# A change to a kernel

A Trainium2 kernel in raw Bass. Each change is traced through the code before it is run; then its result is given, and at the end why.

## The inputs

From the reference program:

~~~python
D_MODEL = 1024
BATCH = 1
SEQ = 256
DEPTH = 1
SSD_INNER = D_MODEL
SSD_HEAD_DIM = 64
SSD_HEADS = SSD_INNER // SSD_HEAD_DIM
SSD_GROUPS = 4
SSD_STATE = 128
SSD_CHUNK = 128
SSD_CONV = 4
SSD_BC = SSD_GROUPS * SSD_STATE
SSD_CONV_CH = SSD_INNER + 2 * SSD_BC
DT_MIN = 0.001
DT_MAX = 0.1
ATT_HEAD_DIM = 64
ATT_HEADS = D_MODEL // 128
ATT_INNER = ATT_HEADS * ATT_HEAD_DIM
Q_BLOCK = 128
N_GROUPS = 4
EXPERTS_PER_GROUP = 4
N_EXPERTS = N_GROUPS * EXPERTS_PER_GROUP
TOP_K = 2
EXPERT_FF = D_MODEL // 2
IN_SIZES = (SSD_INNER, SSD_CONV_CH, SSD_HEADS, ATT_INNER, ATT_INNER, ATT_INNER, ATT_HEADS, D_MODEL, D_MODEL)
N_IN = sum(IN_SIZES)
N_MOD = 6
DEEPNORM_ALPHA = (2 * DEPTH) ** 0.25
DEEPNORM_BETA = (8 * DEPTH) ** -0.25
LN_EPS = 1e-5
DEPTH_2 = 2
HEAD_DIM = 64
ROPE_THETA = 10000.0
NORM_EPS = 1e-6
QUERY_BLOCK = 128
N_MEM = 256
SWA_HEADS = 8
SWA_KV_HEADS = 2
SWA_WINDOW = 128
NSA_HEADS = 8
NSA_KV_GROUPS = 2
NSA_CMP_BLOCK = 32
NSA_CMP_STRIDE = 16
NSA_SEL_BLOCK = 64
def setup_inputs(seed=0):
    out = dict(first_inputs(seed))
    for name, value in second_inputs(seed + 1).items():
        if name != "x":
            out[name + "_2"] = value
    return out
def setup_inputs(seed=0):
    import zlib
    import numpy as np
    out = dict(_drawn_inputs(seed))
    spreads = {}
    factors = {'b_mod': 3.553,
     'conv_b': 5.441,
     'd_skip': 3.688,
     'ssd_norm_w': 4.55,
     'b_router_group': 6.046,
     'b_router_expert': 8.0,
     'swa_sinks_2': 3.651,
     'nsa_pe_k_2': 8.0,
     'mla_q_norm_2': 3.851,
     'norm_xattn_2': 3.464}
    for name, (base, spread) in spreads.items():
        noise = np.random.default_rng([zlib.crc32(name.encode()), seed]).standard_normal(out[name].shape)
        drawn = base * np.exp(spread * noise) if base else spread * noise
        out[name] = jnp.asarray(drawn.astype(out[name].dtype))
    for name, factor in factors.items():
        out[name] = (out[name] * factor).astype(out[name].dtype)
    return out
~~~

## The kernel

This version passes the check below. Parts that the changes do not touch are left out, as marked.

~~~python
import itertools
from contextlib import ExitStack
import numpy as np
import concourse.bass as bass
from concourse import mybir
F32 = mybir.dt.float32
F32R = mybir.dt.float32r
I32 = mybir.dt.int32
ALU = mybir.AluOpType
ACT = mybir.ActivationFunctionType
AX_X = mybir.AxisListType.X
P = 128
SEQ = 256
TB = SEQ // P
D = 1024
KD = D // P
HALF = 512
# ... lines 18 to 20 left out
SSD_HEADS, SSD_P, SSD_GROUPS, SSD_N = 16, 64, 4, 128
# ... lines 22 to 29 left out
FF = D // 2
KF = FF // P
# ... lines 32 to 37 left out
LAYERS = 2
HEADS, HD = 8, 64
CMP_BLOCK, CMP_STRIDE = 32, 16
N_CMP = (SEQ - CMP_BLOCK) // CMP_STRIDE + 1
CMP = N_CMP + 1
# ... lines 43 to 53 left out
SLOT = KD * HALF
# ... lines 55 to 57 left out
    def __init__(self, ap, full, free, given=0):
        self.ap, self.full, self.free, self.given = ap, full, free, given
        self.start, self.per, self.uses, self.total = {}, {}, {}, given
# ... lines 61 to 73 left out
    def nth(self, part, name, rnd=0):
        return self.start[part] + rnd * self.per[part] + self.uses[part][rnd if part == "layer" else 0].index(name) + 1
class Steps:
    def __init__(self, eng, sem):
        self.eng, self.sem, self.base, self.n, self.rnd, self.per = eng, sem, 0, 0, 0, 0
    def begin(self, rnd, per):
        self.n, self.rnd, self.per = 0, rnd, per
    def done(self, ins):
        ins.then_inc(self.sem, 1)
        self.n += 1
    def settle(self):
        self.eng.wait_ge(self.sem, self.base + self.rnd * self.per + self.n)
# ... lines 86 to 89 left out
class Named:
    def __init__(self, sem, **parts):
        self.sem, self.parts, self.start, total = sem, {}, {}, 0
# ... lines 93 to 95 left out
        self.total = total
    def at(self, part, name, rnd=0):
        names = self.parts[part]
        if isinstance(names, tuple):
            return self.start[part] + rnd * len(names[0]) + names[rnd].index(name) + 1
        return self.start[part] + rnd * len(names) + names.index(name) + 1
# ... lines 102 to 112 left out
FOX_STEPS = [("fox", pp, qb) for pp in range(2) for qb in range(TB)]
SWA_STEPS = [("swa", pp, qb) for pp in range(2) for qb in range(TB)]
CMP_STEPS = [("cmp", 0, qb) for qb in range(TB)]
SEL_STEPS = [("sel", pp, qb) for pp in range(2) for qb in range(TB)]
WIN_STEPS = [("win", pp, qb) for pp in range(2) for qb in range(TB)]
MLA_STEPS = [("mla", pp, qb) for pp in range(2) for qb in range(TB)]
X_STEPS = [("x", pp, qb) for pp in range(2) for qb in range(TB)]
MIXER_STEPS = SWA_STEPS + SEL_STEPS + CMP_STEPS + WIN_STEPS + MLA_STEPS
LAYER_STEPS = MIXER_STEPS + X_STEPS
# ... lines 122 to 126 left out
    done = sum(GATE_PARTS_AT[:n])
# ... lines 128 to 135 left out
SPLIT_X = [f"{tag}{i}" for tag, n in (("mix", 4), ("oa", 2), ("ob", 2), ("oc", 2), ("mem", 4), ("mg", 4), ("hx", 4), ("ox", 2), ("hf", 4)) for i in range(n)]
# ... lines 137 to 140 left out
def step_tag(step):
    return f"{step[0]}{step[1]}{step[2]}"
def heads_of(step):
    return 2 if step[0] == "x" else 4
def keys_of(step):
    return SEQ if step[2] == 1 or step[0] == "x" else P
# ... lines 147 to 155 left out
    place, at, landed = {}, 0, [0] * SLOTS
# ... lines 157 to 167 left out
    return place
PLACE = place_chunks()
def down_order(l):
# ... lines 171 to 177 stand in the diff
            return ctx.enter_context(nc.sbuf_tensor(name, shape, dt))
        def sem(name):
            return ctx.enter_context(nc.semaphore(name))
# ... lines 181 to 187 left out
        ident = sb("ident", [P, P])
# ... lines 189 to 191 left out
        cmp_mask = sb("cmp_mask", [P, TB, CMP])
# ... lines 193 to 228 left out
        den = sb("den", [P, 4, HEADS])
        rden = sb("rden", [P, 2, HEADS])
        sink_neg = sb("sink_neg", [P, HEADS])
        sink_e = sb("sink_e", [P, 4, HEADS])
# ... lines 233 to 246 left out
        def view(at, *shape):
            n = int(np.prod(shape))
            assert at + n <= ARENA, (at, shape)
            v = arena[:, at:at + n]
            if len(shape) == 2:
                v = v.rearrange("p (a b) -> p a b", b=shape[1])
            elif len(shape) == 3:
                v = v.rearrange("p (a b c) -> p a b c", b=shape[1], c=shape[2])
            return v
        GATES_AT = 12 * D + CONV_TILES * (SEQ + CONV_K - 1) + TB * D
        at = 0
# ... lines 258 to 306 left out
        probs_t = view(at + 2048, 4, 2, P)
# ... lines 308 to 311 left out
        PW = C_G
        at = 0
        proj = view(at, TB, PW)
# ... lines 315 to 326 left out
        merged = view(at, TB, D)
        at += 2048
        kt = view(at, 8, SEQ)
        at += 2048
# ... lines 331 to 337 stand in the diff
        at += 1024
        lat = view(at, TB, MLA_Q + MLA_KV)
        new_v = view(at, TB, HALF)
        at += TB * (MLA_Q + MLA_KV)
# ... lines 342 to 345 left out
        cmp_v = view(at, HEADS, HD)
        at += HEADS * HD
        assert at <= S_AT, (at, S_AT)
        rope_tmp = view(S_AT, 1, 2048)
        kc_twice = view(S_AT + 2048, TB, HALF)
# ... lines 351 to 357 stand in the diff
        mem_t = view(S_AT, KD, SEQ)
        assert at <= ARENA, at
        QT_AT, LAT_AT = TB * PW + TB * 3 * D + 2816, TB * PW + TB * 3 * D + 2816 + 8192
# ... lines 361 to 382 left out
        ROT_AT, KT_AT = QT_AT - 2816, QT_AT + 2048
        o_low = {"a": view_r("oa_low", LAT_AT - 1024, KF, SEQ), "b": view_r("ob_low", SLOT, KF, SEQ), "c": view_r("oc_low", ROT_AT, KF, SEQ)}
        o_high = {"a": view_r("oa_high", ROT_AT + 1024, KF, SEQ), "b": view_r("ob_high", KT_AT, KF, SEQ), "c": view_r("oc_high", KT_AT + 1024, KF, SEQ)}
# ... lines 386 to 393 left out
        G0, G1 = bank("g0", 0, 1), bank("g1", 1, 1)
        S, PT = bank("s", 2, 2), bank("p", 4, 2)
        O, X = bank("o", 6, 1), bank("x", 7, 1)
# ... lines 397 to 447 left out
        x_high = Named(sem("x_high"), layer=(LAYERS, SPLIT_X))
# ... lines 449 to 470 left out
        rows = Named(sem("rows_ready"), first=(1, ["h_left", "h_right", "gy0", "gy1", "mg0", "mg1", "h2_0", "h2_1"]),
                     layer=(LAYERS, ["swa", "nsa", "twice", "lat", "mk", "blk", "hcv", "mla_v", "ob", "mem", "merged"]))
        masked = Named(sem("scores_masked"), first=(1, [step_tag(s) for s in FOX_STEPS]), layer=(LAYERS, [step_tag(s) for s in LAYER_STEPS]))
        probs = Named(sem("probs_ready"), first=(1, [step_tag(s) for s in FOX_STEPS]), layer=(LAYERS, [step_tag(s) for s in LAYER_STEPS]))
# ... lines 475 to 480 stand in the diff
        used = {}
        def chunk(eng, part, name, rnd=0):
            slot, count, per = PLACE[part, name]
# ... lines 484 to 489 left out
        def gate_number(name, q, rnd):
            return len(GATE_PARTS) * rnd + GATE_PARTS.index((name, q)) + 1
# ... lines 492 to 497 left out
        def _(pe):
            def claim(b, name, rnd=0):
                v = b.turn(name, rnd)
                if not (isinstance(v, int) and v == 0):
                    pe.wait_ge(b.free, v)
# ... lines 503 to 509 left out
            def turned(part, tag, n, rnd=0, first=None):
                for r in range(max(0, n - 2) if first is None else first, n):
                    b = (X, O)[r % 2]
                    pe.wait_ge(b.free, b.nth(part, f"{tag}{r}", rnd))
            def turn_rows(tag, pieces, rnd=0, size=P, ready={}, first=0):
                for r in range(2 * first, len(pieces), 2):
                    if r // 2 in ready:
                        pe.wait_ge(*ready[r // 2])
                    b = (X, O)[r // 2 % 2]
                    claim(b, f"{tag}{r // 2}", rnd)
                    for i, piece in enumerate(pieces[r:r + 2]):
                        for tb in range(TB):
                            ins = pe.transpose(b.ap[0:size, i * SEQ + tb * P:i * SEQ + (tb + 1) * P], piece(tb), ident[:, :])
                    ins.then_inc(b.full, 1)
# ... lines 524 to 567 left out
            def score_step(part, step, q, kk, rnd=0):
                kind, pp, qb = step
# ... lines 570 to 582 left out
            def turn_probs(part, step, rnd=0):
                tag, kbs = step_tag(step), keys_of(step) // P
# ... lines 585 to 592 left out
            def output_step(part, step, v, rnd=0, width=HD):
                tag, kbs = step_tag(step), keys_of(step) // P
                claim(O, tag, rnd)
                pe.wait_ge(PT.free, PT.nth(part, tag, rnd))
                for i in range(heads_of(step)):
                    for b in range(kbs):
                        ins = pe.matmul(O.ap[:, i * width:(i + 1) * width], probs_t[:, i, b, :], v(step, i, b),
                                        start=b == 0, stop=b == kbs - 1)
                ins.then_inc(O.full, 1)
# ... lines 602 to 683 left out
                pe.wait_ge(rows.sem, rows.at("first", ("h_left", "h_right")[half]))
# ... lines 685 to 709 left out
                pe.wait_ge(low_ready.sem, low_ready.at("first", "xbc0"))
# ... lines 711 to 724 left out
            pe.wait_ge(low_ready.sem, low_ready.at("first", "xbc0a"))
# ... lines 726 to 804 left out
                pe.wait_ge(rows.sem, rows.at("first", f"gy{tb}"))
                turn_block("gy", tb, lambda k: ssd_y[:, tb, k * P:(k + 1) * P])
            def mg_block(tb):
                pe.wait_ge(rows.sem, rows.at("first", f"mg{tb}"))
# ... lines 809 to 838 left out
                pe.wait_ge(rows.sem, rows.at("first", f"h2_{tb}"))
# ... lines 840 to 966 left out
                    pe.wait_ge(x_ready.sem, x_ready.at("layer", f"ffn{r // 2}", l - 1))
# ... lines 968 to 974 left out
            for l in range(LAYERS):
# ... lines 976 to 1002 left out
                pe.wait_ge(low_ready.sem, low_ready.at("layer", "g0a", l))
                w = keys(high_of("g0", l), KD, HALF), keys(ring_r[:, PLACE["layer", "g0"][0], :], KD, HALF)
                product_rows("layer", "g0", "g0", (mix_high, mix_low), w, KD, 0, HALF, l,
                             midway=lambda: pe.wait_ge(low_ready.sem, low_ready.at("layer", "g0", l)))
                pe.wait_ge(rows.sem, rows.at("layer", "lat", l))
# ... lines 1008 to 1018 left out
                pe.wait_ge(rows.sem, rows.at("layer", "twice", l))
                turn_rows("nsc", [pair(kc_twice, 0, i) for i in range(4)], l)
                pe.wait_ge(rows.sem, rows.at("layer", "swa", l))
# ... lines 1022 to 1037 left out
                def mixer_scores(n):
                    step = MIXER_STEPS[n]
                    kind, pp, qb = step
                    if kind == "cmp":
                        claim(S, step_tag(step), l)
                        for pr, f in itertools.product(range(4), range(2)):
                            ins = pe.matmul(S.ap[:, f * HALF + pr * CMP:f * HALF + (pr + 1) * CMP], kt[f * HD:(f + 1) * HD, 4 + pr, qb * P:(qb + 1) * P],
                                            cmp_k[f * HD:(f + 1) * HD, f * CMP:(f + 1) * CMP], start=True, stop=True)
                        ins.then_inc(S.full, 1)
                    elif kind in ("sel", "win"):
                        at_k = 2 + (kind == "win")
                        score_step("layer", step, qt[:, 4:8, :], kt[:, at_k:at_k + 1, :], l)
                    else:
                        score_step("layer", step, qt, kt, l)
                def mixer_turn(n):
                    step = MIXER_STEPS[n]
# ... lines 1054 to 1074 stand in the diff
                turn_rows("nsq", [pair(nsa_q, 0, i) for i in range(4)]
                          + [lambda tb: nsa_k[:, tb, 0:P], lambda tb: nsa_k[:, tb, P:2 * P]], l)
                mixer_scores(1)
                for n in range(len(MIXER_STEPS)):
# ... lines 1079 to 1081 left out
                    if n + 2 == len(SWA_STEPS):
                        turned("layer", "nsq", 3, l)
                    if n + 2 == FIRST_CMP:
                        turned("layer", "nsr", 2, l)
                        pe.wait_ge(X.free, X.nth("layer", "cmpkv", l))
                    if n + 2 == FIRST_MLA:
                        pe.wait_ge(rows.sem, rows.at("layer", "mla_v", l))
                        turn_rows("mq", [lambda tb, h=h: mla_q[:, tb, h * MLA_QK:(h + 1) * MLA_QK] for h in range(HEADS)], l, MLA_QK)
# ... lines 1090 to 1093 left out
                    if n == AT_CMPH:
                        w = ring[:, PLACE["layer", "cmp"][0], 0:2 * 16 * HD].rearrange("p (v j n) -> p v j n", v=2, j=16)
                        chunk(pe, "layer", "cmp", l)
                        pe.wait_ge(rows.sem, rows.at("layer", "blk", l))
                        claim(X, "cmph", l)
                        for v in range(2):
                            for j in range(16):
                                ins = pe.matmul(X.ap[0:HD, v * 2 * CMP:(v + 1) * 2 * CMP], w[:, v, j, :], cmp_blk[:, v, j, :], start=j == 0, stop=j == 15)
                        ins.then_inc(X.full, 1)
                        used["layer", "cmp"] = (X, "cmph")
                    if n == AT_CMPKV:
                        pe.wait_ge(rows.sem, rows.at("layer", "hcv", l))
                        claim(X, "cmpkv", l)
                        pe.matmul(X.ap[:, 0:2 * CMP], w2_k[:, :, :].rearrange("p a b -> p (a b)"),
                                  cmp_h[:, 2, :, :].rearrange("p g n -> p (g n)"), start=True, stop=True)
                        pe.matmul(X.ap[:, 64:64 + HD], cmp_hv[:, :, :, :].rearrange("p g h n -> p (g h n)"), w2_v[:, :], start=True, stop=True)\
                            .then_inc(X.full, 1)
                    if n == 0:
                        gate_part("g1", 0, [1])
# ... lines 1113 to 1124 stand in the diff
                    turn_rows("mg", [lambda tb, k=k: merged[:, tb, k * P:(k + 1) * P] for k in range(4 * r + 4)], l, first=2 * r)
                def query_half(r):
# ... lines 1127 to 1138 stand in the diff
                product_rows("layer", "brc", "brc1", (o_high["c"], o_low["c"]), w, KF, HALF, HALF, l)
                turned("layer", "mem", 4, l)
                def merged_ready():
                    pe.wait_ge(rows.sem, rows.at("layer", "merged", l))
# ... lines 1143 to 1145 left out
                turned("layer", "mg", 2, l, 0)
                product_rows("layer", "out0", "out0", (mg_high, h_low), split_chunk("out0", KD, HALF, l), KD, 0, HALF, l,
                             midway=lambda: turned("layer", "mg", 4, l))
# ... lines 1149 to 1169 left out
                queries(1, 0, KD).then_inc(G0.full, 1)
                queries(2, KD // 2, KD)
                pe.wait_ge(G0.free, G0.nth("layer", "xq", l))
                score_step("layer", X_STEPS[0], qt, kt, l)
                queries(3, 0, KD).then_inc(G1.full, 1)
# ... lines 1175 to 1180 left out
                pe.wait_ge(G1.free, G1.nth("layer", "xq", l))
                score_step("layer", X_STEPS[2], qt, kt, l)
                pe.wait_ge(G0.free, G0.nth("layer", "memv", l))
# ... lines 1184 to 1188 left out
                pe.wait_ge(O.free, O.nth("layer", step_tag(X_STEPS[1]), l))
# ... lines 1190 to 1208 left out
                pe.wait_ge(O.free, O.nth("layer", step_tag(X_STEPS[-1]), l))
# ... lines 1210 to 1239 left out
                pe.wait_ge(rstd_ready.sem, rstd_ready.at("layer", "ffn", l))
# ... lines 1241 to 1404 left out
            sync.wait_ge(rows.sem, rows.at("first", "h2_1"))
# ... lines 1406 to 1498 left out
                pool.wait_ge(var_ready.sem, var_ready.at("first", name))
# ... lines 1500 to 1508 left out
        def _(act):
# ... lines 1510 to 1528 left out
            def take(part, name, dst, func=ACT.Copy, scale=1.0, rnd=0, only=range(2)):
                for i in only:
# ... lines 1531 to 1533 left out
                    src = b.ap[:, 0:d.free_size()]
                    if len(d.shape) == 3:
                        src = src.rearrange("p (a n) -> p a n", n=d.shape[2])
                    elif len(d.shape) == 4:
                        src = src.rearrange("p (a b n) -> p a b n", b=d.shape[2], n=d.shape[3])
# ... lines 1539 to 1549 left out
            def turned_high(tag, tiles, dst, rnd, gains=None, start=0):
                for k in range(start, tiles):
                    b, i = (X, O)[k // 2 % 2], k % 2
                    if i == 0:
                        act.wait_ge(b.full, b.nth("layer", f"{tag}{k // 2}", rnd))
                    if gains is not None:
                        ins = act.activation(dst[:, k, :], b.ap[:, i * SEQ:(i + 1) * SEQ], ACT.Copy, scale=gains[:, k:k + 1])
                    elif i == 1:
                        ins = act.activation(dst[:, k - 1:k + 1, :], b.ap[:, :].rearrange("p (k n) -> p k n", n=SEQ), ACT.Copy)
                    if i == 1:
                        ins.then_inc(x_high.sem, 1)
# ... lines 1561 to 1719 left out
            for l in range(LAYERS):
                def done(tag):
                    b = banks_of("layer", tag)[1]
                    return b.full, b.nth("layer", tag, l)
# ... lines 1724 to 1732 left out
                    act.wait_ge(x_ready.sem, x_ready.at("layer", "ffn1", l - 1))
# ... lines 1734 to 1737 left out
                act.wait_ge(rstd_ready.sem, rstd_ready.at("layer", "mix", l))
# ... lines 1739 to 1760 left out
                act.wait_ge(var_ready.sem, var_ready.at("layer", "qn", l))
                square_rows("layer", "kvn", lambda tb: proj[:, tb, C_KV:C_KR], lambda tb: lat[:, tb, MLA_Q:], l)
                act.activation(branch_g[:, :, :], proj[:, :, C_BG:C_QA], ACT.Tanh, scale=0.5).then_inc(bg_tanhed, 1)
# ... lines 1764 to 1767 left out
                def make_gate_high(name, q):
                    slot, count, per = PLACE["layer", name]
                    act.wait_ge(landed[slot], count + l * per)
                    if name != "g1":
                        before = f"g{int(name[1:]) - 1}"
                        if q == KD // 2 - 1:
                            act.wait_ge(G1.full, G1.nth("layer", before, l))
                        else:
                            act.wait_ge(gate_used, (KD // 2 - 1) * (5 * l + int(name[1:]) - 2) + q + 1)
                    act.activation(gate_high_w[q], gate_piece(name, q, ring), ACT.Copy).then_inc(gate_high, 1)
# ... lines 1778 to 1780 left out
                for i in range(2):
                    for tb, b in enumerate(G):
# ... lines 1783 to 1786 left out
                        act.activation(new_v[:, tb, i * SEQ:(i + 1) * SEQ].rearrange("p (h d) -> p h d", d=HD), kv[:, :, HD:], ACT.Copy).then_inc(b.free, 1)
                        if i == 0:
                            if tb == 1:
                                act.wait_ge(rows.sem, rows.at("layer", "swa", l))
# ... lines 1791 to 1800 left out
                def mixer_exp(n):
# ... lines 1802 to 1805 left out
                    act.wait_ge(masked.sem, masked.at("layer", step_tag(step), l))
                    act.activation(scores[:, n % 2, 0, 0:P], scores[:, n % 2, 0, 0:P], ACT.Exp, scale=-1.0).then_inc(probs.sem, 1)
                mixer_exp(0)
                for n, step in enumerate(MIXER_STEPS):
                    if n + 1 < len(MIXER_STEPS):
                        mixer_exp(n + 1)
                    act.wait_ge(PT.full, PT.nth("layer", step_tag(step), l))
                    if step[0] == "cmp":
                        act.activation(probs_t[:, 0, 0, :], PT.ap[:, 0:P], ACT.Copy).then_inc(PT.free, 1)
# ... lines 1815 to 1821 left out
                    if n == AT_CMPH:
                        act.wait_ge(X.full, X.nth("layer", "cmph", l))
                        act.activation(cmp_h[:, 0:2].rearrange("p v g n -> p (v g n)"), X.ap[0:HD, 0:4 * CMP], ACT.Tanh, scale=0.5).then_inc(cmp_tanhed, 1)
# ... lines 1825 to 1828 left out
                    if n + 2 < len(MIXER_STEPS):
                        for part in gate_parts(n + 2):
                            make_gate_high(*part)
                    if n == FIRST_MLA:
                        act.wait_ge(rows.sem, rows.at("layer", "mla_v", l))
                        make_high("bra", l)
# ... lines 1835 to 1841 stand in the diff
                square_rows("layer", "mem", lambda tb: mem_rows[:, tb, :], lambda tb: mem_t[:, :, :].rearrange("p k n -> p (k n)")[:, tb * D:(tb + 1) * D], l)
                turned_high("mem", KD // 2, mem_high, l, g_col[:, G_MEM:])
                make_high("memk", l, done("brb1"))
                turned_high("mem", KD, mem_high, l, g_col[:, G_MEM:], KD // 2)
                make_high("out0", l, done("brc1"))
                for half in range(2):
                    take("layer", "memk", lambda j: kt[:, 2 * j:2 * j + 2, :], rnd=l, only=[half])
                    turned_high("mg", (half + 1) * KD // 2, mg_high, l, start=half * KD // 2)
                make_high("out1", l, done("memk"))
                make_high("xq", l, done("out0"))
                turned_high("hx", KD, hx_high, l, g_col[:, G_XATTN:])
# ... lines 1853 to 1858 left out
                act.wait_ge(squares.sem, squares.at("layer", "xattn", l))
# ... lines 1860 to 1870 left out
                if l + 1 == LAYERS:
                    act.dma_start(x_gain[:, :], t["norm_final_2"].rearrange("(a n) -> a n", a=1).broadcast_to([P, D])).then_inc(in_ln, 16)
                square_rows("layer", "ffn", lambda tb: x_rows[:, tb, :], lambda tb: h_rows[:, tb, :], l)
                act.wait_ge(X.full, X.nth("layer", "root", l))
                act.activation(root_row[:, 0, :], X.ap[:, 0:SEQ], ACT.Copy).then_inc(X.free, 1)
                def hidden_high(c):
                    act.wait_ge(G1.free, G1.nth("layer", f"gu{c}", l))
                    act.activation(ff_high[:, 2 * c:2 * c + 2, :], ff_t[:, 2 * c:2 * c + 2, :], ACT.Copy).then_inc(ff_high_ready, 1)
                for c in range(KFF // 2):
                    act.wait_ge(G0.free, G0.nth("layer", f"gu{c}", l))
# ... lines 1881 to 1893 left out
                act.wait_ge(x_ready.sem, x_ready.at("layer", f"ffn{tb}", LAYERS - 1))
                act.activation(h_rows[:, tb, :], x_rows[:, tb, :], ACT.Square, accum_out=square_sum[:, tb:tb + 1]).then_inc(squares.sem, 1)
        @block.vector
        def _(dve):
            st = Steps(dve, dve_steps)
            def over(v, n):
                return v.unsqueeze(2).broadcast_to([v.shape[0], v.shape[1], n])
            def across(v, n):
                return v.unsqueeze(1).broadcast_to([v.shape[0], n, v.shape[1]])
            def gain_turned(part, tag, tiles, dst, gains, rnd=0):
                for r in range((tiles + 1) // 2):
                    b, n = (X, O)[r % 2], min(2, tiles - 2 * r)
                    dve.wait_ge(b.full, b.nth(part, f"{tag}{r}", rnd))
                    dve.tensor_tensor(dst[:, 2 * r:2 * r + n, :], b.ap[:, 0:n * SEQ].rearrange("p (k n) -> p k n", n=SEQ),
                                      over(gains[:, 2 * r:2 * r + n], SEQ), ALU.mult).then_inc(b.free, 1)
            def turned_low(tag, tiles, dst, high, rnd, gains=None, start=0):
                for k in range(start, tiles):
                    b, i = (X, O)[k // 2 % 2], k % 2
                    if i == 0:
                        dve.wait_ge(x_high.sem, x_high.at("layer", f"{tag}{k // 2}", rnd))
                    if gains is not None:
                        ins = dve.scalar_tensor_tensor(dst[:, k, :], b.ap[:, i * SEQ:(i + 1) * SEQ], gains[:, k:k + 1],
                                                       high[:, k, :].bitcast(F32), ALU.mult, ALU.subtract)
                    elif i == 1:
                        ins = dve.tensor_tensor(dst[:, k - 1:k + 1, :], b.ap[:, :].rearrange("p (k n) -> p k n", n=SEQ),
                                                high[:, k - 1:k + 1, :].bitcast(F32), ALU.subtract)
                    if i == 1:
                        ins.then_inc(b.free, 1)
            def make_low(name, part="layer", rnd=0):
                n, slot = chunk_size(name), PLACE[part, name][0]
                dve.wait_ge(high_ready.sem, high_ready.at(part, *in_round(name, rnd)))
                dve.tensor_tensor(ring_r[:, slot, 0:n], ring[:, slot, 0:n], high_of(name, rnd)[:, 0:n].bitcast(F32), ALU.subtract).then_inc(low_ready.sem, 1)
# ... lines 1926 to 1950 left out
            def mask_step(part, step, rnd=0):
                kind, pp, qb = step
# ... lines 1953 to 1980 left out
            def finish_step(part, step, dst, rnd=0, gate=None, width=HD, first=False):
                tag = step_tag(step)
                n = masked.parts[part].index(tag)
                nh = heads_of(step)
                total, inv = den[:, n % 4, 0:nh], rden[:, n % 2, 0:nh]
                dve.wait_ge(probs.sem, probs.at(part, tag, rnd))
                if step[0] == "swa":
                    st.done(dve.tensor_tensor(total, total, sink_e[:, n % 4, 4:8], ALU.add))
                    st.settle()
                st.done(dve.reciprocal(inv, total))
                st.settle()
                if gate is not None:
                    inv4 = inv.rearrange("p (f r) -> p f r", f=2)
                    st.done(dve.tensor_tensor(inv4, inv4, gate, ALU.mult))
                    st.settle()
                dve.wait_ge(O.full, O.nth(part, tag, rnd))
                o4 = O.ap[:, 0:nh * width].rearrange("p (i d) -> p i d", d=width)
                if gate is None or first:
                    if len(dst.shape) == 4:
                        o4 = o4.rearrange("p (f r) d -> p f r d", f=2)
                        w = over(inv, width).rearrange("p (f r) d -> p f r d", f=2)
                    else:
                        w = over(inv, width)
                    dve.tensor_tensor(dst, o4, w, ALU.mult).then_inc(O.free, 1)
                    return None
                dve.tensor_tensor(o_tmp[:, :, :], o4, over(inv, width), ALU.mult).then_inc(O.free, 1)
                dve.wait_ge(O.free, O.nth(part, tag, rnd))
                return dve.tensor_tensor(dst, dst, o_tmp[:, :, :].rearrange("p (f r) d -> p f r d", f=2), ALU.add)
# ... lines 2009 to 2025 left out
            def crossed(o):
                return lambda s: o[:, s[2], :].rearrange("p (f a r d) -> p f a r d", f=2, a=2, d=HD)[:, :, s[1], :, :]
# ... lines 2028 to 2031 left out
            def add_modulation(i, ks=range(KD)):
# ... lines 2033 to 2037 left out
                w, total = keys(place, KD, HALF), mod_cols(i)
# ... lines 2039 to 2053 left out
            def take_modulation(i):
# ... lines 2055 to 2057 left out
                dst, src = mod_cols(i), b.ap[:, 0:HALF]
                if i // 2 == 4:
                    dst, src = by_group(dst), in_groups(src)
# ... lines 2061 to 2085 left out
                dve.wait_ge(rows.sem, rows.at("first", name))
# ... lines 2087 to 2095 left out
                dve.wait_ge(high_ready.sem, high_ready.at("first", name))
# ... lines 2097 to 2209 left out
            for pp, b in enumerate((S, PT)):
                sums = b.ap[:, :].rearrange("p (i n) -> p i n", n=SEQ)
# ... lines 2212 to 2236 left out
            for r in range(4):
# ... lines 2238 to 2240 left out
                src = b.ap[:, :].rearrange("p (h d) -> p h d", d=SSD_P)
# ... lines 2242 to 2266 left out
                dve.wait_ge(squares.sem, squares.at("first", f"gy{tb}"))
                dve.tensor_scalar(var_in[:, one_tb], square_sum[:, one_tb], 1.0 / D, LN_EPS, ALU.mult, ALU.add).then_inc(var_ready.sem, 1)
                dve.wait_ge(rstd_ready.sem, rstd_ready.at("first", f"gy{tb}"))
# ... lines 2270 to 2332 left out
                dve.wait_ge(rstd_ready.sem, rstd_ready.at("first", f"ln1_{tb}"))
# ... lines 2334 to 2342 left out
                dve.wait_ge(rstd_ready.sem, rstd_ready.at("first", f"h2_{tb}"))
# ... lines 2344 to 2541 left out
            for l in range(LAYERS):
                if l:
                    mix_low_half(l, 1)
                dve.wait_ge(squares.sem, squares.at("layer", "mix", l))
                dve.tensor_scalar(var_in[:, :], square_sum[:, :], 1.0 / D, RMS_EPS, ALU.mult, ALU.add).then_inc(var_ready.sem, 1)
                dve.wait_ge(rstd_ready.sem, rstd_ready.at("layer", "mix", l))
# ... lines 2548 to 2580 left out
                dve.wait_ge(rows.sem, rows.at("layer", "swa", l))
                rope([(by_head(nsa_q[:, tb, :]), by_head(proj[:, tb, C_BQ:C_KC]), tb) for tb in range(TB)]
                     + [(by_head(nsa_k[:, tb, 0:P]), by_head(proj[:, tb, C_KS:C_VS]), tb) for tb in range(TB)]
                     + [(by_head(nsa_k[:, tb, P:]), by_head(proj[:, tb, C_KW:C_VW]), tb) for tb in range(TB)], hh, cos64, sin64).then_inc(rows.sem, 1)
# ... lines 2585 to 2587 left out
                ins.then_inc(rows.sem, 1)
                for half, name in enumerate(("g0a", "g0")):
                    slot, part = PLACE["layer", "g0"][0], slice(half * SLOT // 2, (half + 1) * SLOT // 2)
                    dve.wait_ge(high_ready.sem, high_ready.at("layer", name, l))
                    dve.tensor_tensor(ring_r[:, slot, part], ring[:, slot, part], high_of("g0", l)[:, part].bitcast(F32), ALU.subtract).then_inc(low_ready.sem, 1)
                st.done(rms_rows("layer", "qn", MLA_Q, RMS_EPS, lambda tb: proj[:, tb, C_QA:C_KV], lambda tb: lat[:, tb, 0:MLA_Q], l))
                rms_rows("layer", "kvn", MLA_KV, RMS_EPS, lambda tb: proj[:, tb, C_KV:C_KR], lambda tb: lat[:, tb, MLA_Q:], l).then_inc(rows.sem, 1)
# ... lines 2595 to 2597 left out
                def make_gate_low(name, q):
                    dve.wait_ge(gate_high, gate_number(name, q, l))
                    dve.tensor_tensor(gate_piece(name, q, ring_r), gate_piece(name, q, ring), gate_high_w[q].bitcast(F32), ALU.subtract).then_inc(gate_low, 1)
# ... lines 2601 to 2606 left out
                dve.wait_ge(rows.sem, rows.at("layer", "nsa", l))
# ... lines 2608 to 2619 left out
                ins.then_inc(rows.sem, 1)
                def make_blocks():
# ... lines 2622 to 2624 left out
                    for v in range(2):
                        for half in range(2):
                            lanes = slice(HD * half, HD * half + HD)
                            for hi in range(2):
                                src = kc_t[lanes, v, :, 16 * hi:16 * hi + SEQ].rearrange("p g (n j a) -> p j g n a", j=8, a=2)[:, :, :, :, half]
# ... lines 2630 to 2634 left out
                    ins.then_inc(rows.sem, 1)
                def gate_blocks():
                    dve.wait_ge(cmp_tanhed, l + 1)
                    dve.scalar_tensor_tensor(cmp_h[:, 2:4].rearrange("p v g n -> p (v g n)"), cmp_h[:, 0:2].rearrange("p v g n -> p (v g n)"), 1.0,
                                             X.ap[0:HD, 0:4 * CMP], ALU.add, ALU.mult).then_inc(X.free, 1)
                    dve.wait_ge(X.free, X.nth("layer", "cmph", l))
                    dve.tensor_copy(cmp_hv[:, :, :, :], cmp_h[:, 3].unsqueeze(2).broadcast_to([HD, 2, HEADS // 2, CMP])).then_inc(rows.sem, 1)
                def take_blocks():
                    dve.wait_ge(X.full, X.nth("layer", "cmpkv", l))
                    st.done(dve.tensor_copy(cmp_k[:, :], X.ap[:, 0:2 * CMP]))
                    dve.tensor_tensor(cmp_v[:, :, :], across(X.ap[:, 64:64 + HD], HEADS), over(head_of[:, :], HD), ALU.mult).then_inc(X.free, 1)
                def block_scores(n):
                    return scores[:, n % 2, 0, 0:P].rearrange("p (h n) -> p h n", n=CMP)
                def mask_blocks(n, step):
# ... lines 2649 to 2662 left out
                    dve.tensor_tensor(s8, s8, over(neg_max[:, n % 2, :], CMP), ALU.subtract).then_inc(masked.sem, 1)
                def total_blocks(n, step):
                    dve.wait_ge(probs.sem, probs.at("layer", step_tag(step), l))
                    st.done(dve.tensor_reduce(den[:, n % 4, :], block_scores(n), AX_X, ALU.add))
                    st.settle()
                    st.done(dve.tensor_scalar(den[:, n % 4, :], den[:, n % 4, :], 0.5, None, ALU.max))
                    st.settle()
                    st.done(dve.reciprocal(rden[:, n % 2, :], den[:, n % 4, :]))
                    st.settle()
# ... lines 2672 to 2684 stand in the diff
                    step = MIXER_STEPS[n]
                    if step[0] == "cmp":
                        mask_blocks(n, step)
                    else:
# ... lines 2689 to 2714 stand in the diff
                    if n + 2 < len(MIXER_STEPS):
                        for part in gate_parts(n + 2):
                            make_gate_low(*part)
                    if n == 3:
                        for r, b in ((1, O), (2, X)):
                            dve.wait_ge(b.free, b.nth("layer", f"nsq{r}", l))
                        dve.tensor_copy(mla_v, new_v).then_inc(rows.sem, 1)
# ... lines 2722 to 2724 left out
                        gate_blocks()
                    if n == AT_CMPKV:
                        take_blocks()
# ... lines 2728 to 2734 stand in the diff
                        for tb, b in enumerate(banks_of("layer", f"br{name}{half}")):
                            m = merged[:, tb, half * HALF:(half + 1) * HALF]
                            g = gate_t[:, tb, j * D + half * HALF:j * D + (half + 1) * HALF]
# ... lines 2738 to 2746 left out
                    if j == 0:
                        make_low("brc", rnd=l)
                        rms_rows("layer", "mem", D, RMS_EPS, lambda tb: mem_rows[:, tb, :], lambda tb: mem_rows[:, tb, :], l).then_inc(rows.sem, 1)
# ... lines 2750 to 2753 left out
                ins.then_inc(rows.sem, 1)
# ... lines 2755 to 2767 left out
                dve.wait_ge(squares.sem, squares.at("layer", "xattn", l))
                dve.tensor_scalar(var_in[:, :], square_sum[:, :], 1.0 / D, RMS_EPS, ALU.mult, ALU.add).then_inc(var_ready.sem, 1)
                dve.wait_ge(rstd_ready.sem, rstd_ready.at("layer", "xattn", l))
# ... lines 2771 to 2784 left out
                dve.wait_ge(squares.sem, squares.at("layer", "ffn", l))
                dve.tensor_scalar(var_in[:, :], square_sum[:, :], 1.0 / D, RMS_EPS, ALU.mult, ALU.add).then_inc(var_ready.sem, 1)
                dve.wait_ge(rstd_ready.sem, rstd_ready.at("layer", "ffn", l))
                st.done(dve.tensor_scalar(ffn_scale[:, :], rstd[:, :], 0.5, None, ALU.mult))
                make_low("gu1", rnd=l)
                def hidden_low(c):
                    v = ff_t[:, 2 * c:2 * c + 2, :]
                    dve.wait_ge(ff_high_ready, l * (KFF // 2) + c + 1)
                    dve.tensor_tensor(ff_low[:, 2 * c:2 * c + 2, :], v, ff_high[:, 2 * c:2 * c + 2, :].bitcast(F32), ALU.subtract).then_inc(ff_low_ready, 1)
                for c in range(KFF // 2):
                    if c == 0:
                        dve.wait_ge(X.free, X.nth("layer", "root", l))
                    dve.wait_ge(G0.full, G0.nth("layer", f"gu{c}", l))
                    dve.tensor_tensor(ff_tmp[:, 4 + c % 2, :].rearrange("p (k n) -> p k n", n=SEQ), G0.ap[:, :].rearrange("p (k n) -> p k n", n=SEQ),
                                      across(root_row[:, 0, :], 2), ALU.mult).then_inc(G0.free, 1)
                    dve.wait_ge(gate_tanhed, l * (KFF // 2) + c + 1)
                    dve.scalar_tensor_tensor(ff_tmp[:, 2 + c % 2, :], ff_tmp[:, c % 2, :], 1.0, ff_tmp[:, 4 + c % 2, :], ALU.add, ALU.mult).then_inc(gated, 1)
                    dve.wait_ge(G1.full, G1.nth("layer", f"gu{c}", l))
                    dve.wait_ge(gated, l * (KFF // 2) + c + 1)
                    dve.tensor_tensor(ff_t[:, 2 * c:2 * c + 2, :].rearrange("p k n -> p (k n)"), ff_tmp[:, 2 + c % 2, :], G1.ap[:, :], ALU.mult)\
                        .then_inc(G1.free, 1)
# ... lines 2806 to 2877 left out
~~~

## The check

Each version is built for the chip and then run in the instruction-level simulator with its race detector on. The run must end, and the outputs must be finite and agree with the reference within bounds. A version can fail by a data race, a semaphore race, a deadlock, NaN or inf, wrong values, a read of memory that it has not written, or a refusal by the build. The simulator fills memory that was never written with NaN and refuses most reads of bytes that still belong to an earlier tile.

## Change 1, to the kernel above

~~~diff
--- before.py
+++ after.py
@@ -171,7 +171,7 @@
     if l + 1 < LAYERS:
         return [(half, tb) for half in range(2) for tb in range(TB)]
     return [(half, tb) for tb in range(TB) for half in range(2)]
-LAYER_USES = {"G0": 34, "G1": 33, "S": 29, "P": 30, "O": 45, "X": 30}
+LAYER_USES = {"G0": 34, "G1": 33, "S": 29, "P": 30, "O": 42, "X": 27}
 def two_blocks(nc, t, out):
     with ExitStack() as ctx, nc.allow_non_contiguous_dma(reason="small vectors turned onto partitions"):
         def sb(name, shape, dt=F32):
@@ -331,7 +331,8 @@
         kc_t = arena[:, at + 1024:at + 1024 + 4 * 272].rearrange("p (v g n) -> p v g n", v=2, g=2)
         cmp_blk = arena[:, at + 2112:at + 3136].rearrange("p (v j n) -> p v j n", v=2, j=16)
         cmp_tmp = arena[:, at + 3136:at + 3136 + HALF].rearrange("p (h d) -> p h d", d=HD)
-        o_a, o_b, o_c = (view(at + 1024 * i, TB, HALF) for i in range(3))
+        o_a = view(at, TB, HALF)
+        heads_t = {name: view(at + 1024 * i, KF, SEQ) for i, name in enumerate("abc")}
         lat_t = view(at + 1024, 5, SEQ)
         at += 3072
         o_t = view(at, KF, SEQ)
@@ -351,7 +352,7 @@
         ff_tmp = view(S_AT, 6, HALF)
         root_row = view(S_AT + 6 * HALF, 1, SEQ)
         at = S_AT + 3072
-        o_tmp = view(at, 4, HD)
+        o_tmp = view(at, 2, P)
         at += 256
         mla_v = rot[:, 0, 0:1024].rearrange("p (t n) -> p t n", t=TB)
         mem_rows = h_rows
@@ -475,6 +476,9 @@
         in_layer, in_mem = sem("in_layer"), sem("in_mem")
         mod_parts = sem("mod_parts")
         g_col_ready, last_used = sem("g_col_ready"), sem("last_used")
+        inverse_ready, blocks_scaled, heads_low_ready = sem("inverse_ready"), sem("blocks_scaled"), sem("heads_low_ready")
+        weight_ready = sem("weight_ready")
+        WEIGHED = [step for step in MIXER_STEPS if step[0] != "cmp"]
         bg_tanhed, cmp_tanhed = sem("bg_tanhed"), sem("cmp_tanhed")
         last_rows, out_ready = sem("last_rows"), sem("out_ready")
         dve_steps, act_steps, pool_steps = sem("vector_steps"), sem("scalar_steps"), sem("gpsimd_steps")
@@ -1054,21 +1058,40 @@
                     if step[0] != "cmp":
                         turn_probs("layer", step, l)
                         return
-                    pe.wait_ge(probs.sem, probs.at("layer", step_tag(step), l))
+                    pe.wait_ge(blocks_scaled, len(CMP_STEPS) * l + CMP_STEPS.index(step) + 1)
                     claim(PT, step_tag(step), l)
                     pe.transpose(PT.ap[:, 0:P], scores[:, n % 2, 0, 0:P], ident[:, :]).then_inc(PT.full, 1)
+                def turned_output(step, v):
+                    tag, kbs = step_tag(step), keys_of(step) // P
+                    claim(O, tag, l)
+                    pe.wait_ge(inverse_ready, len(WEIGHED) * l + WEIGHED.index(step) + 1)
+                    inverse = rden[:, MIXER_STEPS.index(step) % 2, 0:4]
+                    for i in range(4):
+                        half, c = i % 2, 2 + i // 2
+                        ins = pe.matmul(O.ap[half * HD:(half + 1) * HD, c * P:(c + 1) * P], inverse[:, i:i + 1].broadcast_to([P, HD]), ident[:, :],
+                                        start=True, stop=True)
+                    ins.then_inc(weight_ready, 1)
+                    pe.wait_ge(PT.free, PT.nth("layer", tag, l))
+                    for c in range(2):
+                        for b in range(kbs):
+                            for half in range(2):
+                                ins = pe.matmul(O.ap[half * HD:(half + 1) * HD, c * P:(c + 1) * P], v(2 * c + half, b), probs_t[:, 2 * c + half, b, :],
+                                                start=b == 0, stop=b == kbs - 1)
+                    ins.then_inc(O.full, 1)
                 def mixer_output(n):
                     step = MIXER_STEPS[n]
                     if step[0] == "cmp":
                         claim(O, step_tag(step), l)
                         pe.wait_ge(PT.free, PT.nth("layer", step_tag(step), l))
-                        pe.matmul(O.ap[:, :], probs_t[:, 0, 0, :], cmp_v[:, :, :].rearrange("p h d -> p (h d)"), start=True, stop=True)\
-                            .then_inc(O.full, 1)
+                        v = cmp_v[:, :, :].rearrange("p h d -> p (h d)")
+                        for c in range(KF):
+                            ins = pe.matmul(O.ap[:, c * P:(c + 1) * P], v[:, c * P:(c + 1) * P], probs_t[:, 0, 0, :], start=True, stop=True)
+                        ins.then_inc(O.full, 1)
                     elif step[0] == "mla":
-                        output_step("layer", step, lambda s, i, b: mla_v[:, b, (4 * s[1] + i) * HD:(4 * s[1] + i + 1) * HD], l)
+                        turned_output(step, lambda i, b: mla_v[:, b, (4 * step[1] + i) * HD:(4 * step[1] + i + 1) * HD])
                     else:
                         at_v = {"swa": C_AV, "sel": C_VS, "win": C_VW}[step[0]]
-                        output_step("layer", step, lambda s, i, b: proj[:, b, at_v + HD * (i // 2):at_v + HD * (i // 2 + 1)], l)
+                        turned_output(step, lambda i, b: proj[:, b, at_v + HD * (i // 2):at_v + HD * (i // 2 + 1)])
                 mixer_scores(0)
                 pe.wait_ge(rows.sem, rows.at("layer", "nsa", l))
                 turn_rows("nsr", [pair(proj, C_BQ, i) for i in range(4)], l)
@@ -1113,12 +1136,6 @@
                     for part in gate_parts(n)[n == 0:]:
                         gate_part(*part)
                     mixer_output(n)
-                for name, src in (("a", o_a), ("b", o_b), ("c", o_c)):
-                    if name == "b":
-                        pe.wait_ge(rows.sem, rows.at("layer", "ob", l))
-                    else:
-                        pe.wait_ge(O.free, O.nth("layer", step_tag((SWA_STEPS if name == "a" else MLA_STEPS)[-1]), l))
-                    turn_rows(f"o{name}", [lambda tb, k=k, s=src: s[:, tb, k * P:(k + 1) * P] for k in range(KF)], l)
                 def mem_half(r):
                     turn_rows("mem", [lambda tb, k=k: mem_rows[:, tb, k * P:(k + 1) * P] for k in range(4 * r + 4)], l, first=2 * r)
                 def merged_half(r):
@@ -1127,12 +1144,12 @@
                     for b in banks_of("layer", f"out{r}"):
                         pe.wait_ge(b.free, b.nth("layer", f"out{r}", l))
                     turn_rows("hx", [lambda tb, k=k: x_rows[:, tb, k * P:(k + 1) * P] for k in range(4 * r + 4)], l, first=2 * r)
-                for name in "ab":
-                    turned("layer", f"o{name}", 2, l)
+                for i, name in enumerate("ab"):
+                    pe.wait_ge(heads_low_ready, 6 * l + 2 * i + 2)
                     product_wide("layer", f"br{name}", (o_high[name], o_low[name]), l)
                 pe.wait_ge(rows.sem, rows.at("layer", "mem", l))
                 mem_half(0)
-                turned("layer", "oc", 2, l)
+                pe.wait_ge(heads_low_ready, 6 * l + 6)
                 w = split_chunk("brc", KF, D, l)
                 product_rows("layer", "brc", "brc0", (o_high["c"], o_low["c"]), w, KF, 0, HALF, l, last=False)
                 mem_half(1)
@@ -1835,7 +1852,12 @@
                 act.wait_ge(O.full, O.nth("layer", step_tag(MLA_STEPS[-1]), l))
                 act.dma_start(mem_rows[:, :, :], t["mem_2"][0].rearrange("(b p) n -> p b n", p=P)).then_inc(in_mem, 16)
                 for name in "abc":
-                    turned_high(f"o{name}", KF, o_high[name], l)
+                    if name == "b":
+                        act.wait_ge(rows.sem, rows.at("layer", "ob", l))
+                    else:
+                        act.wait_ge(O.free, O.nth("layer", step_tag((SWA_STEPS if name == "a" else MLA_STEPS)[-1]), l))
+                    for r in range(2):
+                        act.activation(o_high[name][:, 2 * r:2 * r + 2, :], heads_t[name][:, 2 * r:2 * r + 2, :], ACT.Copy).then_inc(x_high.sem, 1)
                 make_high("brb", l)
                 make_high("brc", l, done("bra1"))
                 act.wait_ge(in_mem, 16 + l * 16)
@@ -2672,13 +2694,32 @@
                     g0 = branch_g[:, step[2], :].rearrange("p (h b) -> p h b", b=3)[:, :, 0]
                     st.done(dve.tensor_tensor(rden[:, n % 2, :], rden[:, n % 2, :], g0, ALU.mult))
                     st.settle()
+                    dve.tensor_tensor(block_scores(n), block_scores(n), over(rden[:, n % 2, :], CMP), ALU.mult).then_inc(blocks_scaled, 1)
+                def block_of(step, chunks):
+                    return heads_t["b" if step[0] in ("sel", "cmp", "win") else "a" if step[0] == "swa" else "c"][:, chunks, step[2] * P:(step[2] + 1) * P]
                 def finish_blocks(n, step):
-                    tag, o = step_tag(step), o_b[:, step[2], :].rearrange("p (h d) -> p h d", d=HD)
+                    tag, o = step_tag(step), block_of(step, slice(0, KF))
+                    dve.wait_ge(O.free, O.nth("layer", step_tag(MIXER_STEPS[n - 1]), l))
                     dve.wait_ge(O.full, O.nth("layer", tag, l))
-                    dve.tensor_tensor(cmp_tmp, O.ap[:, :].rearrange("p (h d) -> p h d", d=HD), over(rden[:, n % 2, :], HD), ALU.mult).then_inc(O.free, 1)
+                    dve.tensor_tensor(o, o, O.ap[:, :].rearrange("p (c q) -> p c q", q=P), ALU.add).then_inc(O.free, 1)
                     dve.wait_ge(O.free, O.nth("layer", tag, l))
-                    st.done(dve.tensor_tensor(o, o, cmp_tmp, ALU.add))
-                    st.settle()
+                def mixer_inverse(n):
+                    step = MIXER_STEPS[n]
+                    if step[0] == "cmp":
+                        total_blocks(n, step)
+                        return
+                    total, inv = den[:, n % 4, 0:4], rden[:, n % 2, 0:4]
+                    dve.wait_ge(probs.sem, probs.at("layer", step_tag(step), l))
+                    if step[0] == "swa":
+                        st.done(dve.tensor_tensor(total, total, sink_e[:, n % 4, 4:8], ALU.add))
+                        st.settle()
+                    ins = dve.reciprocal(inv, total)
+                    if step[0] in ("sel", "win"):
+                        st.done(ins)
+                        st.settle()
+                        inv4 = inv.rearrange("p (f r) -> p f r", f=2)
+                        ins = dve.tensor_tensor(inv4, inv4, branch(1 + (step[0] == "win"), step), ALU.mult)
+                    ins.then_inc(inverse_ready, 1)
                 def branch(i, s):
                     return branch_g[:, s[2], :].rearrange("p (f a r b) -> p f a r b", f=2, a=2, b=3)[:, :, s[1], :, i]
                 def mixer_mask(n):
@@ -2689,26 +2730,31 @@
                         mask_step("layer", step, l)
                 def mixer_finish(n):
                     step = MIXER_STEPS[n]
-                    if step[0] == "swa":
-                        finish_step("layer", step, crossed(o_a)(step), l)
-                    elif step[0] == "sel":
-                        finish_step("layer", step, crossed(o_b)(step), l, branch(1, step), first=True)
-                    elif step[0] == "cmp":
+                    if step[0] == "cmp":
                         finish_blocks(n, step)
-                    elif step[0] == "win":
-                        ins = finish_step("layer", step, crossed(o_b)(step), l, branch(2, step))
-                        if step == WIN_STEPS[-1]:
-                            ins.then_inc(rows.sem, 1)
-                        else:
-                            st.done(ins)
-                            st.settle()
+                        return
+                    pp = step[1]
+                    out_t = block_of(step, slice(2 * pp, 2 * pp + 2) if step[0] == "mla" else slice(pp, KF, 2))
+                    dve.wait_ge(weight_ready, len(WEIGHED) * l + WEIGHED.index(step) + 1)
+                    sums, weight = (O.ap[:, i * SEQ:(i + 1) * SEQ].rearrange("p (c q) -> p c q", q=P) for i in range(2))
+                    st.done(dve.tensor_copy(o_tmp[:, :, :], weight))
+                    st.settle()
+                    dve.wait_ge(O.full, O.nth("layer", step_tag(step), l))
+                    if step[0] != "win":
+                        dve.tensor_tensor(out_t, sums, o_tmp[:, :, :], ALU.mult).then_inc(O.free, 1)
+                        return
+                    dve.tensor_tensor(o_tmp[:, :, :], sums, o_tmp[:, :, :], ALU.mult).then_inc(O.free, 1)
+                    dve.wait_ge(O.free, O.nth("layer", step_tag(step), l))
+                    ins = dve.tensor_tensor(out_t, out_t, o_tmp[:, :, :], ALU.add)
+                    if step == WIN_STEPS[-1]:
+                        ins.then_inc(rows.sem, 1)
                     else:
-                        finish_step("layer", step, o_c[:, step[2], step[1] * SEQ:(step[1] + 1) * SEQ].rearrange("p (i d) -> p i d", d=HD), l)
+                        st.done(ins)
+                        st.settle()
                 mixer_mask(0)
                 mixer_mask(1)
                 for n, step in enumerate(MIXER_STEPS):
-                    if step[0] == "cmp":
-                        total_blocks(n, step)
+                    mixer_inverse(n)
                     if n + 2 < len(MIXER_STEPS):
                         mixer_mask(n + 2)
                     mixer_finish(n)
@@ -2728,7 +2774,10 @@
                     if n == FIRST_MLA + 1:
                         make_low("bra", rnd=l)
                 for name in "abc":
-                    turned_low(f"o{name}", KF, o_low[name], o_high[name], l)
+                    for r in range(2):
+                        dve.wait_ge(x_high.sem, x_high.at("layer", f"o{name}{r}", l))
+                        dve.tensor_tensor(o_low[name][:, 2 * r:2 * r + 2, :], heads_t[name][:, 2 * r:2 * r + 2, :],
+                                          o_high[name][:, 2 * r:2 * r + 2, :].bitcast(F32), ALU.subtract).then_inc(heads_low_ready, 1)
                 make_low("brb", rnd=l)
                 for j, name in enumerate("abc"):
                     for half in range(2):
~~~

### Trace

1. The hunks in order.
- `LAYER_USES`: O 45→42, X 30→27.
- `o_b`, `o_c` go; `heads_t` a, b, c of shape [KF=4, SEQ=256] take the same 3072 words; `o_a` stays, aliasing `heads_t["a"]`.
- `o_tmp` goes from [4, 64] to [2, 128], still 256 words.
- New semaphores `inverse_ready`, `blocks_scaled`, `heads_low_ready`, `weight_ready`; `WEIGHED` is the 16 non-cmp mixer steps.
- PE: the cmp transpose waits on `blocks_scaled`; `turned_output` writes weights into O columns 256:512, raises `weight_ready`, writes sums into O columns 0:256, raises `O.full`; the cmp output becomes four matmuls.
- PE: `turn_rows` for oa, ob, oc removed.
- PE: `turned` for oa, ob, oc replaced by `heads_low_ready` waits.
- ACT: `o_high` copied from `heads_t`.
- DVE: cmp scores scaled by `rden`; `finish_blocks` adds O into `heads_t["b"]`; new `mixer_inverse`.
- DVE: `mixer_finish` copies the weights out of O, then multiplies.
- DVE: `o_low` formed from `heads_t`.

2. Bank use counts. Each removed `turn_rows` had 4 pieces, so r = 0, 2: one X claim and one O claim. Three names remove 3 X and 3 O uses: 30−3 = 27, 45−3 = 42. Each mixer step still claims O once, raises `O.full` once and `O.free` once on DVE. The constants agree.

3. New semaphore counts. `WEIGHED` = 4 swa + 4 sel + 4 win + 4 mla = 16. `mixer_inverse` raises `inverse_ready` once per non-cmp step; PE waits for 16l + index + 1: 1 at n=0, 9 at n=10 (first win), 32 at l=1, n=17. `weight_ready` has the same numbering. `blocks_scaled` gets 2 per layer, waits 2l+1 and 2l+2. `heads_low_ready` gets 6 per layer; waits 6l+2, 6l+4, 6l+6. `x_high` still gets oa0, oa1, ob0, ob1, oc0, oc1, as `SPLIT_X` lists. Each semaphore is raised only by `then_inc` on compute instructions of one engine, so no wait is ambiguous.

4. Bank O inside `turned_output`. `O, X = bank("o", 6, 1), bank("x", 7, 1)`: O is a single 2 KiB bank, 512 fp32 columns. For n=0 (swa00, kbs=1):
- PE writes `O.ap[half * HD:(half + 1) * HD, c * P:(c + 1) * P]` with c = 2, 2, 3, 3 and half = 0, 1, 0, 1: columns 256:512, partitions 0:128. The last raises `weight_ready` to 1.
- PE then waits only `pe.wait_ge(PT.free, PT.nth("layer", tag, l))`, which ACT raises after copying `probs_t`, and writes c = 0, 1: columns 0:256, partitions 0:128, same bank.
- DVE in `mixer_finish(0)` waits `dve.wait_ge(weight_ready, ...)` for 1, then runs `dve.tensor_copy(o_tmp[:, :, :], weight)`, reading columns 256:512 on all 128 partitions. Its `dve.wait_ge(O.full, ...)` comes after that copy.

Is the copy ordered against the sum matmuls? After `weight_ready` PE waits on nothing that DVE raises after the copy: `st.done` feeds `dve_steps`, which only DVE waits on, and `O.free` is raised later. `PT.free` comes from ACT, which does not depend on the copy. DVE, for its part, has not seen `O.full`. Both sides are released by the same event and neither waits for the other. The columns are disjoint, but the Trainium skill, page "PSUM — Partial Sum Buffer", states that two engines on one bank and quadrant collide even at different addresses, that a colliding reader gets wrong data, and that PSUM is to be guarded by bank and quadrant. All four quadrants are shared here. This is an unordered TensorE write and VectorE read in bank 6, at n=0 of layer 0 and at all 16 weighed steps of each layer.

5. Accumulation bits in the sums. With kbs=2, c=0: b=0 half 0 (start, quadrants 0–1), b=0 half 1 (start, quadrants 2–3), then b=1 for both without start. The two groups occupy different quadrants, so neither clears the other. The c=1 starts come after the c=0 groups have ended, and clear bits only, so the c=0 sums and the weights keep their data. The sums are formed correctly.

6. Operands of the new matmuls. Output partitions start at 0 or 64 with M=64; both operands start at partition 0 with K=128; N=128 stays within the bank. `inverse[:, i:i + 1].broadcast_to([P, HD])` is an fp32 stationary operand with free step 0; on that the Trainium skill does not say, so it remains an open risk of refusal. Its product is out[d, q] = inv[q, i], the wanted per-column weight. The final multiply has one PSUM input, `sums`, and one SBUF input, which is legal.

7. Reuse of `rden[:, n % 2]`. PE now reads it. DVE rewrites slot n%2 in `mixer_inverse(n + 2)`, after `mixer_finish(n)` has waited on `weight_ready` (or `O.full` for cmp), so the PE read has completed. PE's read follows `inverse_ready`, attached to the last writer. For n=8 (cmp) only DVE touches `rden`, with `st.settle()` before the scaling.

8. Layout. Head i of a step lands at half = i%2, chunk c = i//2 for both sums and weights (`2 + i // 2`). For swa, i = (f, r), global head 4f + 2pp + r, whose transposed chunk is 2f + pp: `slice(pp, KF, 2)` gives pp, pp+2. For mla the head is 4pp + i, chunk 2pp + c: `slice(2 * pp, 2 * pp + 2)`. For cmp, chunk c takes `v[:, c * P:(c + 1) * P]`, heads 2c and 2c+1. The indices match the removed transposes.

9. First writes of `heads_t["b"]`. sel steps n=4..7 write all four chunks for both qb by plain multiply; cmp (n=8, 9) and win (n=10..13) add afterwards. `finish_blocks(8)` waits `O.free` of step 7, whose increment sits on the last sel write. It ends by waiting on its own `O.free`. Nothing unwritten is read. These regions held `o_b` and `o_c` with writes at the same steps, though each write now spans both qb halves of the old layout; the lines timing `kc_t`, `cmp_blk` and `lat_t` are partly left out.

10. `o_tmp` reuse. The copy at step n+1 overwrites what step n's multiply read. It follows `weight_ready`, which follows PE's `claim(O, tag, l)` on that multiply's `O.free`. For win the add is settled, except the last, which raises `rows.sem`; `mixer_inverse(14)` and its PE round trip do not wait on that value in the printed lines, a possible same-engine hazard at n=14, far later than step 4.

11. Removed waits. The `rows "ob"` and `O.free` waits move to ACT ahead of the `o_high` copies; DVE's `o_low` follows `x_high`, PE follows `heads_low_ready`. `o_low["a"]` overlaying `o_t` and the others are written after the last mla step, as before.

12. Deadlock. DVE `mixer_inverse(n)` needs `probs`, then `mixer_mask(n + 2)` needs scores; PE needs `inverse_ready` only in `mixer_output(n)` and `blocks_scaled` in the cmp turn. The order of turn and scores in PE's loop is left out. Since `total_blocks(n)` precedes `mixer_mask(n + 2)` and follows `mixer_finish(n - 1)`, a turn of step n issued before `mixer_output(n - 1)` would hang at n=8; the printed lines do not show that, and it would come after n=0.

13. Weighing. Counts, layout and first writes hold. The step-0 stationary operand is an unproven build risk. The fault of step 4 is missing ordering on every schedule and is met at the first mixer step of layer 0, before the possibilities of steps 10 and 12. The forecast is a data race: a PSUM bank conflict on O between the `weight` copy and the sum matmuls.

Verdict before the run: it fails with a data race (chance of passing: 17 in 100).

### Result

The version failed with a data race.

~~~text
PsumBankConflict: PSUM bank conflict (core 0): PE WRITE(ps_o) and the earlier DVE READ(ps_o) both use PSUM bank 6, partitions 0-31, and nothing orders them: the earlier instruction is DVE instruction #680 and engine PE is only synchronized with DVE instructions through #675.
Prior Instruction I-12275 : DVE TensorCopy wait:S[weight_ready]>=1 out=[dt.float32@arena_set+30768:[[31100, 128], [1, 256]]] in=[dt.float32@ps_o_set+256:[[512, 128], [1, 256]]]  update:S[vector_steps]++1
Current Instruction I-2732 :  PE Matmult wait:S[p_free]>=13 out=[dt.float32@ps_o_set:[[512, 64], [1, 128]]] in=[dt.float32@arena_set+29744:[[31100, 128], [1, 128]], dt.float32@arena_set+640:[[31100, 128], [1, 64]]] start_tensor_calc=True stop_tensor_calc=True tile_size=(128, 64) tile_position=(0, 0) 
  Fi
~~~

## Trying a fix

Step 4 found this fault: the Matmult waiting on `p_free` >= 13 writes `ps_o` columns 0:128 in bank 6, unordered after DVE #680's copy from column 256; PE knows DVE only through #675. The copy must wait for `O.full`; `claim` already protects it from later writes.

~~~diff
--- before.py
+++ after.py
@@ -2738,7 +2738,7 @@
                     dve.wait_ge(weight_ready, len(WEIGHED) * l + WEIGHED.index(step) + 1)
                     sums, weight = (O.ap[:, i * SEQ:(i + 1) * SEQ].rearrange("p (c q) -> p c q", q=P) for i in range(2))
+                    dve.wait_ge(O.full, O.nth("layer", step_tag(step), l))
                     st.done(dve.tensor_copy(o_tmp[:, :, :], weight))
                     st.settle()
-                    dve.wait_ge(O.full, O.nth("layer", step_tag(step), l))
                     if step[0] != "win":
                         dve.tensor_tensor(out_t, sums, o_tmp[:, :, :], ALU.mult).then_inc(O.free, 1)
~~~

`O.full` sits on the last sum matmul, so both DVE reads follow every write of the step, and the next writer waits for `O.free`. The sum matmuls clear bits, not the weights. No count changes and PE gains no wait, so no deadlock is added. What remains is what the first failure hid: the left-out turn order at n=8, the `o_tmp` reuse at n=14, and region overlaps in left-out lines. A pass is likely. Chance of passing: 83 in 100.

The patched version passed the check.

The run confirms that `O.full` before the copy clears the reported conflict in the simulator; the patched version was not run on a chip. It cures the fault: both DVE reads of O now follow the step's last matmul. It gives up the overlap of the weight copy with the sum matmuls. The `weight_ready` wait now orders nothing that `O.full` does not, so that semaphore could go.

## Why change 1 failed

The deciding rule comes from the Trainium skill, "PSUM — Partial Sum Buffer": two engines must not use one bank and quadrant at once, even at disjoint columns. Before the change, `finish_step` read O only after `dve.wait_ge(O.full, O.nth(part, tag, rnd))`, which followed the step's last matmul.

By that page a chip raises `PSUM_COLLISION` and can hand the copy wrong weights when the accesses overlap (not run).

The trace in hindsight. Step 4 decided it, and its finding holds: it has the pair, the bank and the first weighed step. Its words "released by the same event" are wrong: `weight_ready` releases the copy and `PT.free` the sum matmuls, as the two waits in the message show. Step 6's doubt on `broadcast_to([P, HD])` is settled for build and simulator, since the failing version built and the patched version keeps that operand. Step 12's hang rested on the left-out order of PE's loop, and the patched version ran to the end. Step 10's possible `o_tmp` hazard at n=14 keeps the same last-win lines in the patched version and was not reported. Step 9's timing of `kc_t`, `cmp_blk` and `lat_t` rested partly on left-out lines; the run reported nothing there. Step 9 is wrong that each write spans both `qb` halves of the old layout: an mla step writes chunks 2pp and 2pp+1, which lie in one 512-word half.

To carry over. When a change packs two results into one PSUM bank and signals the first one early, check that the reader waits on the last matmul into that bank and quadrant, or that PE waits for the read. Disjoint columns do not separate the two engines.
